# A change to a kernel

A Trainium2 kernel in raw Bass. Each change is traced through the code before it is run; then its result is given, and at the end why.

## The inputs

From the reference program:

~~~python
D_MODEL = 1024
BATCH = 1
SEQ = 1024
DEPTH = 1
DEC_BATCH = 8
DEC_SEQ = 1
PAST_LEN = 2048
PAGE_SIZE = 128
MLA_HEADS = 8
QK_NOPE = 64
QK_ROPE = 32
QK_HEAD = QK_NOPE + QK_ROPE
V_HEAD = 64
Q_LORA = 256
KV_LORA = 256
ROPE_THETA = 10000.0
Q_BLOCK = 128
MLA_SCALE = QK_HEAD ** -0.5
C_CONV = 512
CONV_W = 31
MEM_TOKENS = 256
MEM_HEADS = 4
MEM_HD = 128
MEM_W = MEM_HEADS * MEM_HD
MEM_SCALE = MEM_HD ** -0.5
N_BRANCH = 3
IN_COLS = Q_LORA + KV_LORA + QK_ROPE + 2 * C_CONV + MEM_W + N_BRANCH * D_MODEL
N_EXPERTS = 64
TOP_K = 8
D_EXPERT = 256
D_SHARED = 256
ROUTED_SCALE = 2.5
MOE_BLOCK = 128
EPS = 1e-6
kernel_name = 'mla_conformer_memory_moe_decode_step'
~~~

The reference program's inputs, by name, type and shape:

~~~text
x_prompt: float32 [1, 1024, 1024]
x_sample: float32 [8, 1, 1024]
mem_prompt: float32 [1, 256, 1024]
cache_latent: float32 [1, 160, 128, 256]
cache_krope: float32 [1, 160, 128, 32]
state_conv: float32 [1, 8, 30, 512]
cache_mem_k: float32 [1, 8, 256, 4, 128]
cache_mem_v: float32 [1, 8, 256, 4, 128]
page_table: int32 [8, 16]
g_attn_norm: float32 [1, 1024]
w_in: float32 [1, 1024, 5152]
g_q_lora: float32 [1, 256]
w_uq: float32 [1, 256, 768]
g_q_mla: float32 [1, 96]
g_kv_lora: float32 [1, 256]
w_uk: float32 [1, 256, 8, 64]
w_uv: float32 [1, 256, 8, 64]
g_k_mla: float32 [1, 96]
w_o_mla: float32 [1, 512, 1024]
w_dw: float32 [1, 31, 512]
b_dw: float32 [1, 512]
g_conv_ln: float32 [1, 512]
b_conv_ln: float32 [1, 512]
w_conv_out: float32 [1, 512, 1024]
g_mem_norm: float32 [1, 1024]
w_mem_kv: float32 [1, 1024, 1024]
g_q_mem: float32 [1, 128]
g_k_mem: float32 [1, 128]
w_o_mem: float32 [1, 512, 1024]
w_out: float32 [1, 1024, 1024]
g_ffn_norm: float32 [1, 1024]
w_router: float32 [1, 1024, 64]
b_router: float32 [1, 64]
w_e_gate: float32 [1, 64, 1024, 256]
w_e_up: float32 [1, 64, 1024, 256]
w_e_down: float32 [1, 64, 256, 1024]
w_s_gate: float32 [1, 1024, 256]
w_s_up: float32 [1, 1024, 256]
w_s_down: float32 [1, 256, 1024]
~~~

## The kernel

This version passes the check below. Parts that the changes do not touch are left out, as marked.

~~~python
from contextlib import ExitStack
import numpy as np
import concourse.bass as bass
from concourse import mybir
F32 = mybir.dt.float32
BF16 = mybir.dt.bfloat16
I32 = mybir.dt.int32
ALU = mybir.AluOpType
ACT = mybir.ActivationFunctionType
AX = mybir.AxisListType
P = 128
D = 1024
KD = D // P
SEQ = 1024
NT = SEQ // P
DB = 8
TOK = SEQ + DB
NHEAD, NOPE, ROPE, VH = 8, 64, 32, 64
QH = NOPE + ROPE
LORA = 256
KL = LORA // P
CC = 512
KC = CC // P
CW = 31
HIST = CW - 1
MT = 256
MH, MHD = 4, 128
MW = MH * MHD
PAST = 2048
PAGE = 128
NPAGE = PAST // PAGE
NPHYS = DB * NPAGE + (DB * NPAGE + 3) // 4
NE, TOPK, DE = 64, 8, 256
C_KR = 2 * LORA
C_CONV = C_KR + ROPE
C_QM = C_CONV + 2 * CC
C_GATE = C_QM + MW
EPS = 1e-6
SC_MLA = QH ** -0.5
SC_MEM = MHD ** -0.5
def spread(ap, n, at=1):
    v = ap.unsqueeze(at)
    shape = list(v.shape)
    shape[at] = n
    return v.broadcast_to(shape)
class Core:
    def __init__(self, nc):
        self.nc = nc
        self.stack = ExitStack()
        self.sems = []
    def __enter__(self):
        self.stack.__enter__()
        return self
    def __exit__(self, *a):
        if self.sems and a[0] is None:
            self.nc.clear_and_free_semaphores(self.sems)
            self.nc.all_engine_barrier()
        return self.stack.__exit__(*a)
    def sb(self, name, shape, dt=F32):
        return self.stack.enter_context(self.nc.sbuf_tensor(name, shape, dt))
    def ps(self, name, cols=512, dt=F32):
        return self.stack.enter_context(self.nc.psum_tensor(name, [P, cols], dt))
    def sem(self, name):
        self.sems.append(self.nc.alloc_semaphore(name))
        return self.sems[-1]
    def start_at_one(self, engine, sems, names):
        for name in names.split():
            engine.sem_inc(sems[name], 1)
    def block(self):
        return self.nc.Block()
def stage_constants(nc, a, keep):
    with Core(nc) as c:
        loaded = c.sem("constants_loaded")
        cleared = c.sem("buffers_cleared")
        with c.block() as block:
            @block.sync
            def _(sp):
                sp.dma_start(keep.ident[:, :], a["k_ident"]).then_inc(loaded, 16)
                sp.dma_start(keep.cos[:, :, :], a["k_cos"].rearrange("(t p) c -> p t c", p=P)).then_inc(loaded, 16)
                sp.dma_start(keep.sin[:, :, :], a["k_sin"].rearrange("(t p) c -> p t c", p=P)).then_inc(loaded, 16)
                sp.wait_ge(loaded, 48)
            @block.gpsimd
            def _(pool):
                pool.memset(keep.mhalf[:, :], -0.5).then_inc(cleared, 1)
                pool.wait_ge(cleared, 1)
# ... lines 86 to 91 left out
        hT = c.sb("mem_hT", [P, KD, P])
# ... lines 93 to 98 left out
        kn = c.sb("mem_kn", [P, MH, MHD])
        pT = c.ps("mem_pT", 1024)
        pK = c.ps("mem_pK")
        pV = c.ps("mem_pV")
        x_in, w_in, g_in, next_in = c.sem("mem_x_in"), c.sem("mem_w_in"), c.sem("mem_g_in"), c.sem("mem_next_in")
        squares, mean, rsq = c.sem("mem_squares"), c.sem("mem_mean"), c.sem("mem_rsq")
        h_ready, hT_psum, hT_ready, kv_psum = c.sem("mem_h_ready"), c.sem("mem_hT_psum"), c.sem("mem_hT_ready"), c.sem("mem_kv_psum")
        v_ready, k_scaled, k_ready, kT_psum, kT_ready, stored = (c.sem(n) for n in (
            "mem_v_ready", "mem_k_scaled", "mem_k_ready", "mem_kT_psum", "mem_kT_ready", "mem_stored"))
# ... lines 108 to 129 left out
            def _(act):
                act.wait_ge(x_in, 16)
                for t in range(2):
                    act.activation(junk[:, :], x[:, t, :], ACT.Square, accum_out=ss[:, t:t + 1]).then_inc(squares, 1)
                    act.wait_ge(kv_psum, 2 * t + 2)
                    act.activation(k[:, :], pK[:, :], ACT.Copy).then_inc(squares, 1)
                    act.activation(keep.mv[:, t, :], pV[:, :], ACT.Copy).then_inc(v_ready, 1)
                    act.wait_ge(kT_psum, t + 1)
                    act.activation(keep.mkT[:, :, t * P:(t + 1) * P], pT[:, 0:MW].rearrange("p (h n) -> p h n", h=MH),
                                   ACT.Copy).then_inc(kT_ready, 1)
            @block.gpsimd
            def _(pool):
                for t in range(2):
                    pool.wait_ge(mean, 2 * t + 1)
                    pool.tensor_tensor(rs[:, 0:1], ss[:, 2:3], keep.mhalf[:, 0:1], ALU.pow).then_inc(rsq, 1)
                    pool.wait_ge(mean, 2 * t + 2)
                    pool.tensor_tensor(rs[:, 4:8], ss[:, 4:8], keep.mhalf[:, 0:MH], ALU.pow).then_inc(rsq, 1)
# ... lines 147 to 192 left out
        self.sem, self.base, self.per, self.n = sem, t * per, per, 0
# ... lines 194 to 202 left out
def stage_tokens(nc, a, o, keep):
    SM = 16
    with Core(nc) as c:
        w_lat, w_qm, w_uq, w_uk, w_uv = keep.token_weights
# ... lines 207 to 214 left out
        hT = c.sb("hT_tile", [P, KD, P])
# ... lines 216 to 236 left out
        oT = c.sb("oT_tile", [P, 2, 4 * P])
# ... lines 238 to 246 left out
        pT = c.ps("pT", 1024)
# ... lines 248 to 254 left out
        qn, kn, ckv, kr, qmn = keep.qn, keep.kn, keep.ckv, keep.kr, keep.qmn
# ... lines 256 to 260 left out
        S = {n: c.sem("t_" + n) for n in names}
        LOOPS = range(0, NT - 2, 2)
        VS = 16
        with c.block() as block:
# ... lines 265 to 486 left out
            def _(pe):
                def front(t):
# ... lines 489 to 523 left out
                def attention(t, nk):
# ... lines 525 to 538 left out
                    def scores(i):
                        if i >= 2:
                            pe.wait_ge(S["s_masked"], 1 + NHEAD * t + i - 1)
                        for j in range(0, nk, 4):
                            to = min(j + 4, nk)
# ... lines 544 to 570 left out
                    mm.then_inc(S["moT_psum"], 1)
                for first in LOOPS:
                    with pe.Fori(first, first + 2) as t:
                        front(t)
                        memory(t)
                        attention(t, first + 2)
                for t in (NT - 2, NT - 1):
                    front(t)
# ... lines 579 to 725 stand in the diff
    JH = NPAGE * NHEAD
    MJ = MT // P
    with Core(nc) as c:
        w_uk = c.sb("ws_uk", [P, KL, NHEAD * NOPE])
        w_uv = c.sb("ws_uv", [P, KL, NHEAD * VH])
        w_ukT = c.sb("ws_ukT", [NOPE, NHEAD, KL, P])
        g_k = c.sb("gs_k", [P, QH])
        table = c.sb("pages", [1, DB * NPAGE], I32)
# ... lines 734 to 755 left out
        sq = [c.sb(f"sqs{p}", [P, NHEAD, NOPE]) for p in range(2)]
        ssk = c.sb("ssk", [P, NPAGE, NHEAD])
        sskr = c.sb("sskr", [P, NPAGE])
        half = c.sb("half", [P, JH])
# ... lines 760 to 767 left out
        mkT = c.sb("mkTs", [P, MJ * MH, P])
# ... lines 769 to 776 left out
        pT = c.ps("pTs", 1024)
        pK = [c.ps("pKs0"), c.ps("pKs1")]
        pS, pX, pC, pR = c.ps("pSs"), c.ps("pXs"), c.ps("pCs"), c.ps("pRs")
        S = {n: c.sem("s_" + n) for n in """w_in table_in set_v set_a set_p set_d cleared kr_sq rot_v rot_ready krT_psum krT_ready
# ... lines 781 to 783 left out
        lat_in = [c.sem(f"s_lat_in{p}") for p in range(2)]
        mem_in = [c.sem(f"s_mem_in{p}") for p in range(2)]
        LOADS = 16 * 2 * NPAGE
        with c.block() as block:
            @block.sync
            def _(sp):
                sp.dma_start(table[:, :], a["page_table"].rearrange("(o b) n -> o (b n)", o=1)).then_inc(S["table_in"], 16)
                sp.dma_start(w_uk[:, :, :], a["w_uk"][0].rearrange("(k p) h n -> p k (h n)", p=P)).then_inc(S["w_in"], 16)
                sp.dma_start(w_uv[:, :, :], a["w_uv"][0].rearrange("(k p) h n -> p k (h n)", p=P)).then_inc(S["w_in"], 16)
                sp.dma_start(g_k[:, :], a["g_k_mla"][0].partition_broadcast(P)).then_inc(S["w_in"], 16)
                sp.wait_ge(S["cleared"], 5)
                sp.dma_start(new[0:1, :, 0:LORA], keep.ckv[0:DB, :]).then_inc(S["new_in"], 16)
                sp.wait_ge(S["table_in"], 16)
                with sp.Fori(0, DB // 2) as j:
                    for p in range(2):
                        b = 2 * j + p
                        sp.wait_ge(S["used"], b + 1)
                        for n in range(NPAGE):
                            page = sp.value_load(table[0:1, bass.ds(b * NPAGE + n, 1)], min_val=0, max_val=NPHYS - 1)
                            sp.dma_start(lat[p][:, n, 0:LORA], a["cache_latent"][0][bass.ds(page, 1)].rearrange("o s c -> (o s) c")).then_inc(lat_in[p], 16)
                            sp.dma_start(krp[p][:, n, :], a["cache_krope"][0][bass.ds(page, 1)].rearrange("o s c -> (o s) c")).then_inc(lat_in[p], 16)
                        for dst, name in ((mk, "cache_mem_k"), (mvs, "cache_mem_v")):
                            sp.dma_start(dst[p][:, :, :], a[name][0][bass.ds(b, 1)].rearrange("o (j p) h d -> p (o j) (h d)", p=P)).then_inc(mem_in[p], 16)
            @block.gpsimd
            def _(pool):
                for buf in lat:
                    pool.memset(buf[:, :, LORA:LC], 1.0).then_inc(S["cleared"], 1)
                pool.memset(new[:, :, LORA:LC], 1.0).then_inc(S["cleared"], 1)
                pool.memset(half[:, :], -0.5).then_inc(S["cleared"], 1)
                pool.memset(onesr[:, :], 1.0).then_inc(S["cleared"], 1)
                pool.wait_ge(S["set_v"], 4)
                pool.dma_start(snr[0:1, :, :], sn[:, :]).then_inc(S["set_p"], 16)
                pool.sem_inc(S["used"], 2)
                with pool.Fori(0, DB) as b:
                    for g in range(NG):
                        pool.wait_ge(S["n_ready"], 1 + NG * b + g + 1)
                        if g == 0:
                            pool.wait_ge(S["s_ready"], 1 + 2 * b)
                            pool.sem_inc(S["passed_p"], 1)
                        pool.tensor_tensor(rk[:, 4 * g:4 * g + 4, :], ssk[:, 4 * g:4 * g + 4, :], half[:, 0:4 * NHEAD].rearrange("p (j h) -> p j h", h=NHEAD),
                                           ALU.pow).then_inc(S["r_ready"], 1)
                pool.wait_ge(S["set_p"], 16)
            @block.scalar
            def _(act):
# ... lines 828 to 948 left out
                    v.tensor_tensor(pn[0:1, 0, :], snr[0:1, b, :], mb[0:1, 1, :], ALU.subtract).then_inc(S["centred"], 1)
# ... lines 950 to 968 left out
            def _(pe):
                I = keep.ident
                pe.wait_ge(S["w_in"], 48)
                for half_ in range(2):
                    pe.wait_ge(S["set_a"], half_)
                    for h in range(4):
                        for k in range(KL):
                            at = (h * KL + k) * P
# ... lines 977 to 983 left out
                for i in range(4):
                    for h in range(NHEAD):
                        at = (i * NHEAD + h) * DB
# ... lines 987 to 991 left out
                for k in range(KL):
                    for h in range(NHEAD):
                        at = (k * NHEAD + h) * DB
# ... lines 995 to 1013 left out
                def sequence(j, p, last=False):
# ... lines 1015 to 1017 left out
                    for g in range(NG):
# ... lines 1019 to 1022 left out
                        for i in range(4):
                            n = 4 * g + i
                            if n >= 2:
                                pe.wait_ge(S["sq_ready"], NPAGE * b + n - 1)
# ... lines 1027 to 1052 left out
                    pe.transpose(pX[0:1, 192:192 + MJ * MH], m1[0:MJ * MH, 1:2], I[0:MJ * MH, 0:MJ * MH]).then_inc(S["m1T_psum"], 1)
                    pe.wait_ge(S["m2_ready"], b + 1)
                    pe.matmul(pX[:, 256:272], onesr[0:1, :], m2[0:1, :, :].rearrange("p w h -> p (w h)"), start=True, stop=True).then_inc(S["mb_psum"], 1)
# ... lines 1056 to 1067 left out
                    pe.sem_inc(S["passed"], 1)
# ... lines 1069 to 1074 left out
                        sequence(j, p)
                for p in range(2):
                    sequence(DB // 2 - 1, p, last=p == 1)
                pe.wait_ge(S["ctxT_ready"], 1 + DB)
                for h in range(NHEAD):
                    for k in range(KL):
                        mm = pe.matmul(pK[0][0:DB, h * VH:(h + 1) * VH], ctxT[:, k, h, :], w_uv[:, k, h * VH:(h + 1) * VH], start=k == 0, stop=k == KL - 1)
                mm.then_inc(S["end_psum"], 1)
                pe.wait_ge(S["end_v"], 1)
# ... lines 1084 to 1119 stand in the diff
            def _(act):
                for w in range(2):
# ... lines 1122 to 1172 stand in the diff
GR = 32
NG_E = CAP // GR
GT = -(-(-(-TOK // GR)) // NG_E) * NG_E
ROUND = 12582912.0
def stage_mixer(nc, a, keep):
    NTT = NT + 1
    with Core(nc) as c:
        w_out = c.sb("w_out", [P, KD, D])
        w_r = c.sb("w_router", [P, KD, NE])
# ... lines 1182 to 1185 left out
        before = c.sb("before", [P, P])
        ones = c.sb("ones_f", [P, P])
# ... lines 1188 to 1194 left out
        hT = c.sb("h2T", [P, KD, P])
# ... lines 1196 to 1206 left out
        wt = c.sb("weights", [P, NE])
# ... lines 1208 to 1227 left out
        pX, pT, pD = c.ps("pXf", 1024), c.ps("pTf", 1024), c.ps("pDf", 1024)
        pR, pGU = c.ps("pRf"), c.ps("pGUf")
        w_out_in = [c.sem(f"f_w_out_in{half}") for half in range(2)]
        S = {n: c.sem("f_" + n) for n in """w_in small_in set_p trash_in x_in x_cleared mT_ready x2_psum x2_ready squares
# ... lines 1232 to 1236 left out
        with c.block() as block:
            @block.sync
            def _(sp):
# ... lines 1240 to 1274 left out
            def _(pool):
# ... lines 1276 to 1344 left out
                    v.tensor_scalar(n1[:, :], ss[:, :], 1.0 / D, EPS, ALU.mult, ALU.add).then_inc(S["mean"], 1)
# ... lines 1346 to 1481 left out
def stage_experts(nc, a, o, keep):
    CB = CAP - P
    CQ = D // 4
    W = 4
    Y0 = 3 * W
    with Core(nc) as c:
        wg = [c.sb(f"we_g{p}", [P, KD, DE]) for p in range(W)]
# ... lines 1489 to 1503 left out
        pG = [c.ps(f"pGe{p}") for p in range(2)]
        pU = [c.ps(f"pUe{p}") for p in range(2)]
        pY = [c.ps(f"pYe{i}") for i in range(2)]
        pZ = c.ps("pZe")
        S = {n: c.sem("e_" + n) for n in """table_in rows_ready gi_ready si_ready g_psum u_psum silu_ready h_ready xT_ready y_psum y_act y_vec
            rows_added passed copied""".split()}
# ... lines 1510 to 1530 left out
        with c.block() as block:
# ... lines 1532 to 1586 left out
            def _(act):
# ... lines 1588 to 1610 left out
            def _(v):
                def rows(q):
                    v.wait_ge(S["table_in"], 16 * q + 16)
                    v.wait_ge(S["y_act"], 3 + 3 * NE * q)
                    for i in range(4):
                        at = slice(GR * i, GR * i + GR)
# ... lines 1617 to 1636 left out
                def gate(q, j, r):
                    u = NE * q + W * j + r
                    v.wait_ge(S["silu_ready"], u + 1)
                    v.wait_ge(S["u_psum"], u + 1)
                    v.tensor_tensor(h[r % 2][:, :, :], sg[r % 2][:, :, :], pU[r % 2][:, 0:2 * CAP].rearrange("p (f n) -> p f n", f=2), ALU.mult).then_inc(S["h_ready"], 1)
# ... lines 1642 to 1665 left out
            def _(pe):
                pe.sem_inc(S["y_psum"], Y0)
                def gate_up(q, j, r):
# ... lines 1669 to 1672 left out
                    for dst, w, done in ((pG, wg, "g_psum"), (pU, wu, "u_psum")):
# ... lines 1674 to 1676 left out
                        mm.then_inc(S[done], 1)
                def down(q, j, r):
# ... lines 1679 to 1681 left out
                    for half in range(2):
                        pe.wait_ge(S["y_act"], 3 * u + half + 1)
# ... lines 1684 to 1699 left out
def program(nc, a, o):
    keep = Keep()
    keep.o_dram = nc.dram_tensor("attention_out", [NT, P, 2, 4 * P], F32, kind="Internal").ap()
    keep.h_dram = nc.dram_tensor("tokens_normed", [ROWS, D], F32, kind="Internal").ap()
    keep.acc_dram = nc.dram_tensor("sums", [ROWS, D], F32, kind="Internal").ap()
    keep.table = nc.dram_tensor("slot_records", [GR * NE * GT, 2], F32, kind="Internal").ap()
    with Core(nc) as top:
        keep.ident = top.sb("ident", [P, P])
# ... lines 1708 to 1739 stand in the diff
def constants():
    positions = np.arange((NPAGE + 1) * P)
    positions[PAST:] = PAST
    rates = (10000.0 ** (-np.arange(ROPE // 2, dtype=np.float32) / (ROPE // 2))).astype(np.float32)
    angles = positions.astype(np.float32)[:, None] * rates[None]
    cos, sin = np.cos(angles), np.sin(angles)
    row, column, tile = np.arange(P), np.arange(SEQ), np.arange(NT + 1)
    made = dict(
        ident=np.eye(P),
        cos=np.concatenate([cos, cos], 1),
        sin=np.concatenate([sin, sin], 1),
        mask=np.where(column[None, :] <= column[:, None], 0.0, -1e30),
        before=np.triu(np.ones((P, P)), 1),
# ... lines 1753 to 1782 left out
    for name, (shape, _) in _OUTS.items():
# ... lines 1784 to 1787 left out
~~~

## The check

Each version is built for the chip and then run in the instruction-level simulator with its race detector on. The run must end, and the outputs must be finite and agree with the reference within bounds. A version can fail by a data race, a semaphore race, a deadlock, NaN or inf, wrong values, a read of memory that it has not written, or a refusal by the build. The simulator fills memory that was never written with NaN and refuses most reads of bytes that still belong to an earlier tile. The race detector takes semaphore waits and drains, with what follows from them, as order. Queue order serves between TensorE's matmuls and transposes, except in the row-tile case below; on another engine it does not order a compute instruction's write after an earlier compute instruction's read, whatever the distance. It also counts as data races, when nothing orders them, two engines on one PSUM bank and 32-partition quadrant, reads included; two matmuls from different row tiles of one tiling mode into one bank and quadrant; and two Pool instructions in which different Q7 cores both read or both write the same 16 partitions, the cores being counted from each operand's start partition. A wait on an engine's compute instruction covers its earlier compute instructions. Most reads of SBUF or PSUM bytes last written under another tensor's name are refused, padding included.

## Change 1, to the kernel above

~~~diff
--- before.py
+++ after.py
@@ -579,147 +579,6 @@
                     memory(t)
                     attention(t, NT)
                 front(NT)
-def stage_conv(nc, a, o, keep):
-    GROUPS = ((0, 512), (512, 512), (SEQ, DB))
-    with Core(nc) as c:
-        w = c.sb("w_conv", [P, KD, 2 * CC])
-        taps = c.sb("taps", [P, KC, CW])
-        wrow = c.sb("tap_rows", [CW, CC])
-        b_dw = c.sb("b_dw", [P, KC])
-        g_ln = c.sb("g_ln", [P, KC])
-        b_ln = c.sb("b_ln", [P, KC])
-        sig = c.sb("sig", [P, TOK])
-        hist = c.sb("hist", [P, KC, HIST + SEQ])
-        state = c.sb("state", [120, 2, CC])
-        hist_s = c.sb("hist_s", [P, KC, DB, CW])
-        prod_s = c.sb("prod_s", [P, DB, CW])
-        y = c.sb("y_conv", [P, KC, TOK])
-        mean = c.sb("ln_mean", [P, TOK])
-        ones = c.sb("ones", [P, P])
-        last = c.sb("last_rows", [HIST, CC])
-        last_s = c.sb("last_rows_s", [DB, CC])
-        eps = c.sb("eps", [P, 1])
-        sq = keep.convT
-        pU, pG, pM = c.ps("pU", 1024), c.ps("pG", 1024), c.ps("pM", 1024)
-        pX, pT = c.ps("pX"), c.ps("pTc")
-        w_in = [c.sem(f"c_w_in{i}") for i in range(KC)]
-        S = {n: c.sem("c_" + n) for n in """small_in state_in cleared u_psum sig_ready glu_ready taps_psum taps_ready
-            state_psum state_ready tap conv_s mean_psum mean_ready centred squares var_psum sqrt_ready recip normed
-            conv_ready last_psum last_ready stored state_moved""".split()}
-        with c.block() as block:
-            @block.sync
-            def _(sp):
-                wv = a["w_in"][0].rearrange("(k p) n -> p k n", p=P)
-                sp.dma_start(wrow[:, :], a["w_dw"][0]).then_inc(S["small_in"], 16)
-                for dst, name in ((b_dw, "b_dw"), (g_ln, "g_conv_ln"), (b_ln, "b_conv_ln")):
-                    sp.dma_start(dst[:, :], a[name][0].rearrange("(k p) -> p k", p=P), allow_slow_non_contiguous=True).then_inc(S["small_in"], 16)
-                sp.dma_start(state[:, :, :], a["state_conv"][0].rearrange("(g b) r c -> (b r) g c", g=2)).then_inc(S["state_in"], 16)
-                for i in range(KC):
-                    for part in (i * P, CC + i * P):
-                        sp.dma_start(w[:, :, part:part + P], wv[:, :, C_CONV + part:C_CONV + part + P]).then_inc(w_in[i], 16)
-                sp.dma_start(o["conv_s"][:, 0:HIST - 1, :], a["state_conv"][0][:, 1:HIST, :]).then_inc(S["state_moved"], 16)
-                sp.wait_ge(S["last_ready"], 2)
-                sp.dma_start(o["conv_p"], last[:, :]).then_inc(S["stored"], 16)
-                sp.dma_start(o["conv_s"][:, HIST - 1, :], last_s[:, :]).then_inc(S["stored"], 16)
-                sp.wait_ge(S["stored"], 32)
-                sp.wait_ge(S["state_moved"], 16)
-            @block.gpsimd
-            def _(pool):
-                pool.memset(ones[:, :], 1.0).then_inc(S["cleared"], 1)
-                pool.memset(hist[:, :, 0:HIST], 0.0).then_inc(S["cleared"], 1)
-                pool.memset(eps[:, :], EPS).then_inc(S["cleared"], 1)
-            @block.scalar
-            def _(act):
-                act.wait_ge(S["taps_psum"], 1)
-                act.activation(taps[:, :, :], pT[:, 0:KC * CW].rearrange("p (k n) -> p k n", k=KC), ACT.Copy).then_inc(S["taps_ready"], 1)
-                for g in range(2):
-                    act.wait_ge(S["state_psum"], g + 1)
-                    act.activation(hist_s[:, :, 4 * g:4 * g + 4, 0:HIST],
-                                   pT[:, 0:480].rearrange("p (k b r) -> p k b r", k=KC, b=4), ACT.Copy).then_inc(S["state_ready"], 1)
-                for i in range(KC):
-                    act.wait_ge(S["u_psum"], i + 1)
-                    act.wait_ge(S["glu_ready"], i)
-                    act.activation(sig[:, 0:SEQ], pG[:, :], ACT.Sigmoid)
-                    act.activation(sig[:, SEQ:TOK], pX[:, DB:2 * DB], ACT.Sigmoid).then_inc(S["sig_ready"], 1)
-                act.wait_ge(S["centred"], 1)
-                act.activation(sq[:, :, :], y[:, :, :], ACT.Square).then_inc(S["squares"], 1)
-                act.wait_ge(S["var_psum"], 1)
-                act.activation(mean[:, 0:SEQ], pM[:, :], ACT.Sqrt, scale=1.0 / CC, bias=eps[:, :])
-                act.activation(mean[:, SEQ:TOK], pX[:, 16:16 + DB], ACT.Sqrt, scale=1.0 / CC, bias=eps[:, :]).then_inc(S["sqrt_ready"], 1)
-                for i in range(KC):
-                    act.wait_ge(S["normed"], i + 1)
-                    act.activation(keep.convT[:, i, :], y[:, i, :], ACT.Silu, scale=g_ln[:, i:i + 1], bias=b_ln[:, i:i + 1]).then_inc(S["conv_ready"], 1)
-            @block.vector
-            def _(v):
-                v.wait_ge(S["small_in"], 64)
-                v.wait_ge(S["taps_ready"], 1)
-                v.wait_ge(S["state_ready"], 2)
-                v.wait_ge(S["cleared"], 3)
-                for i in range(KC):
-                    v.wait_ge(S["sig_ready"], i + 1)
-                    v.tensor_tensor(hist[:, i, HIST:], pU[:, :], sig[:, 0:SEQ], ALU.mult)
-                    v.tensor_tensor(hist_s[:, i, :, HIST], pX[:, 0:DB], sig[:, SEQ:TOK], ALU.mult).then_inc(S["glu_ready"], 1)
-                    v.wait_ge(S["glu_ready"], i + 1)
-                    v.tensor_scalar(y[:, i, 0:SEQ], hist[:, i, 0:SEQ], taps[:, i, 0:1], b_dw[:, i:i + 1], ALU.mult, ALU.add).then_inc(S["tap"], 1)
-                    for j in range(1, CW):
-                        v.wait_ge(S["tap"], CW * i + j)
-                        v.scalar_tensor_tensor(y[:, i, 0:SEQ], hist[:, i, j:j + SEQ], taps[:, i, j:j + 1], y[:, i, 0:SEQ],
-                                               ALU.mult, ALU.add).then_inc(S["tap"], 1)
-                    v.tensor_tensor(prod_s[:, :, :], hist_s[:, i, :, :], spread(taps[:, i, :], DB), ALU.mult).then_inc(S["conv_s"], 1)
-                    v.wait_ge(S["conv_s"], 3 * i + 1)
-                    v.tensor_reduce(y[:, i, SEQ:TOK], prod_s[:, :, :], AX.X, ALU.add).then_inc(S["conv_s"], 1)
-                    v.wait_ge(S["conv_s"], 3 * i + 2)
-                    v.tensor_scalar(y[:, i, SEQ:TOK], y[:, i, SEQ:TOK], b_dw[:, i:i + 1], None, ALU.add).then_inc(S["conv_s"], 1)
-                v.wait_ge(S["mean_psum"], 1)
-                v.tensor_scalar(mean[:, 0:SEQ], pM[:, :], -1.0 / CC, None, ALU.mult)
-                v.tensor_scalar(mean[:, SEQ:TOK], pX[:, 0:DB], -1.0 / CC, None, ALU.mult).then_inc(S["mean_ready"], 1)
-                v.wait_ge(S["mean_ready"], 1)
-                v.tensor_tensor(y[:, :, :], y[:, :, :], spread(mean[:, :], KC), ALU.add).then_inc(S["centred"], 1)
-                v.wait_ge(S["sqrt_ready"], 1)
-                v.reciprocal(mean[:, :], mean[:, :]).then_inc(S["recip"], 1)
-                v.wait_ge(S["recip"], 1)
-                for i in range(KC):
-                    v.tensor_tensor(y[:, i, :], y[:, i, :], mean[:, :], ALU.mult).then_inc(S["normed"], 1)
-                v.wait_ge(S["last_psum"], 1)
-                v.tensor_copy(last[:, :], pG[0:HIST, 0:CC]).then_inc(S["last_ready"], 1)
-                v.tensor_copy(last_s[:, :], pG[0:DB, CC:2 * CC]).then_inc(S["last_ready"], 1)
-            @block.tensor
-            def _(pe):
-                pe.wait_ge(S["small_in"], 64)
-                for i in range(KC):
-                    mm = pe.transpose(pT[:, i * CW:(i + 1) * CW], wrow[:, i * P:(i + 1) * P], keep.ident[0:CW, 0:CW])
-                mm.then_inc(S["taps_psum"], 1)
-                pe.wait_ge(S["state_in"], 16)
-                pe.wait_ge(S["taps_ready"], 1)
-                for g in range(2):
-                    pe.wait_ge(S["state_ready"], g)
-                    for i in range(KC):
-                        mm = pe.transpose(pT[:, i * 120:(i + 1) * 120], state[:, g, i * P:(i + 1) * P], keep.ident[0:120, 0:120])
-                    mm.then_inc(S["state_psum"], 1)
-                for i in range(KC):
-                    pe.wait_ge(w_in[i], 32)
-                    pe.wait_ge(S["glu_ready"], i)
-                    for dst, base, xcol in ((pU, 0, 0), (pG, CC, DB)):
-                        for at, n in GROUPS:
-                            out = dst[:, at:at + n] if n == 512 else pX[:, xcol:xcol + n]
-                            for k in range(KD):
-                                mm = pe.matmul(out, w[:, k, base + i * P:base + (i + 1) * P], keep.hT[:, k, at:at + n], start=k == 0, stop=k == KD - 1)
-                    mm.then_inc(S["u_psum"], 1)
-                pe.wait_ge(S["conv_s"], 3 * KC)
-                pe.wait_ge(S["cleared"], 3)
-                for src, done, wait in ((y, "mean_psum", None), (sq, "var_psum", "squares")):
-                    if wait:
-                        pe.wait_ge(S[wait], 1)
-                    for at, n in GROUPS:
-                        out = pM[:, at:at + n] if n == 512 else pX[:, (16 if wait else 0):(16 if wait else 0) + n]
-                        for i in range(KC):
-                            mm = pe.matmul(out, ones[:, :], src[:, i, at:at + n], start=i == 0, stop=i == KC - 1)
-                    mm.then_inc(S[done], 1)
-                for i in range(KC):
-                    pe.transpose(pG[0:HIST, i * P:(i + 1) * P], hist[:, i, SEQ:SEQ + HIST], keep.ident[:, :])
-                for i in range(KC):
-                    mm = pe.transpose(pG[0:DB, CC + i * P:CC + (i + 1) * P], hist_s[:, i, :, HIST], keep.ident[:, :])
-                mm.then_inc(S["last_psum"], 1)
 def stage_sample(nc, a, o, keep):
     LC = LORA + 1
     NG = NPAGE // 4
@@ -1084,36 +943,80 @@
                 for k in range(4):
                     mm = pe.transpose(pX[:, k * DB:(k + 1) * DB], o_s[:, k * P:(k + 1) * P], I8)
                 mm.then_inc(S["end_psum"], 1)
-def stage_merge(nc, a, keep):
-    GROUPS = tuple((i * (TOK // 3), TOK // 3) for i in range(3))
-    NU = 3 * len(GROUPS)
+def stage_merge(nc, a, o, keep):
+    GN = TOK // 3
+    GROUPS = tuple((i * GN, GN) for i in range(3))
+    W = 4
+    NB_GLU, NB_AC, NB_B = KC, 2 * KD, KD
+    U_AC, U_B, U_END = 3 * NB_GLU, 3 * (NB_GLU + NB_AC), 3 * (NB_GLU + NB_AC + NB_B)
+    U_LAST, U_MEAN, U_VAR = U_AC + 12, U_AC + 24, U_AC + 36
+    PROMPT_END = SEQ - 2 * GN
+    NTAP = KC * CW
     with Core(nc) as c:
-        wg = [c.sb(f"w_gate{p}", [P, 3, KD, P]) for p in range(2)]
-        wo = [c.sb(f"w_o{p}", [P, 3, 4, P]) for p in range(2)]
+        ring = [c.sb(f"branch_w{r}", [P, 2 * KD, P]) for r in range(W)]
         oT = c.sb("oT", [P, 2, 4, TOK])
-        sig = c.sb("gate_sig", [P, 3, 512])
-        tmp = c.sb("gated", [P, 512])
+        sig = c.sb("gate_sig", [P, 3, GN])
+        tmp = c.sb("gated", [P, GN])
+        taps = c.sb("taps", [P, KC, CW])
+        wrow = c.sb("tap_rows", [CW, CC])
+        b_dw = c.sb("b_dw", [P, KC])
+        g_ln = c.sb("g_ln", [P, KC])
+        b_ln = c.sb("b_ln", [P, KC])
+        hist = c.sb("hist", [P, KC, HIST + SEQ])
+        hist_s = c.sb("hist_s", [P, KC, DB, CW])
+        prod_s = c.sb("prod_s", [P, DB, CW])
+        y = c.sb("y_conv", [P, KC, TOK])
+        convT = c.sb("convT", [P, KC, TOK])
+        mean = c.sb("ln_mean", [P, TOK])
+        state = convT[0:120, 0:2, 0:CC]
+        ones = c.sb("ones", [P, P])
+        last = c.sb("last_rows", [HIST, CC])
+        last_s = c.sb("last_rows_s", [DB, CC])
+        eps = c.sb("eps", [P, 1])
         pG = [c.ps(f"pGate{i}") for i in range(3)]
-        pY = [c.ps(f"pBranch{i}") for i in range(3)]
-        S = {n: c.sem("m_" + n) for n in "o_in o_sample unit_psum sig_ready unit_used gated".split()}
-        w_in = [c.sem(f"m_w_in{p}") for p in range(2)]
-        w_used = c.sem("m_w_used")
+        pY = [c.ps(f"pBranch{i}") for i in range(2)]
+        pM = c.ps("pM", 1024)
+        pX = c.ps("pSums")
+        pMs = pX[:, 0:2 * DB]
+        S = {n: c.sem("m_" + n) for n in """small_in state_in cleared o_in o_sample unit_psum sig_ready unit_used gated taps_psum taps_ready
+            state_psum state_ready tap conv_s mean_psum mean_ready centred squares var_psum sqrt_ready recip normed conv_ready
+            last_psum last_ready stored state_moved""".split()}
+        w_in = [c.sem(f"m_w_in{r}") for r in range(W)]
+        def columns(name, at, n):
+            return a[name][0].rearrange("(k p) n -> p k n", p=P)[:, :, at:at + n]
         with c.block() as block:
             @block.sync
             def _(sp):
-                def weights(j, p):
-                    cc = 2 * j + p
-                    sp.wait_ge(w_used, cc + 1)
-                    for g in range(3):
-                        sp.dma_start(wg[p][:, g, :, :], a["w_in"][0][:, C_GATE + g * D:C_GATE + (g + 1) * D].rearrange("(k p) n -> p k n", p=P)[:, :, bass.ds(cc * P, P)]).then_inc(w_in[p], 16)
-                    for g, name in enumerate(("w_o_mla", "w_conv_out", "w_o_mem")):
-                        sp.dma_start(wo[p][:, g, :, :], a[name][0].rearrange("(k p) n -> p k n", p=P)[:, :, bass.ds(cc * P, P)]).then_inc(w_in[p], 16)
-                with sp.Fori(0, KD // 2) as j:
-                    for p in range(2):
-                        weights(j, p)
+                def weights(b, parts):
+                    if b >= W:
+                        sp.wait_ge(S["unit_psum"], 3 * (b - W) + 3)
+                    at = 0
+                    for name, col, rows in parts:
+                        sp.dma_start(ring[b % W][:, at:at + rows, :], columns(name, col, P)).then_inc(w_in[b % W], 16)
+                        at += rows
+                for i in range(NB_GLU):
+                    weights(i, (("w_in", C_CONV + i * P, KD), ("w_in", C_CONV + CC + i * P, KD)))
+                    if i == 0:
+                        sp.dma_start(wrow[:, :], a["w_dw"][0]).then_inc(S["small_in"], 16)
+                        for dst, name in ((b_dw, "b_dw"), (g_ln, "g_conv_ln"), (b_ln, "b_conv_ln")):
+                            sp.dma_start(dst[:, :], a[name][0].rearrange("(k p) -> p k", p=P), allow_slow_non_contiguous=True).then_inc(S["small_in"], 16)
+                        sp.dma_start(state, a["state_conv"][0].rearrange("(g b) r c -> (b r) g c", g=2)).then_inc(S["state_in"], 16)
+                sp.dma_start(o["conv_s"][:, 0:HIST - 1, :], a["state_conv"][0][:, 1:HIST, :]).then_inc(S["state_moved"], 16)
+                for cc in range(KD):
+                    weights(NB_GLU + 2 * cc, (("w_in", C_GATE + cc * P, KD), ("w_o_mla", cc * P, 4)))
+                    weights(NB_GLU + 2 * cc + 1, (("w_in", C_GATE + 2 * D + cc * P, KD), ("w_o_mem", cc * P, 4)))
+                sp.wait_ge(S["last_ready"], 2)
+                sp.dma_start(o["conv_p"], last[:, :]).then_inc(S["stored"], 16)
+                sp.dma_start(o["conv_s"][:, HIST - 1, :], last_s[:, :]).then_inc(S["stored"], 16)
+                for cc in range(KD):
+                    weights(NB_GLU + NB_AC + cc, (("w_in", C_GATE + D + cc * P, KD), ("w_conv_out", cc * P, 4)))
+                sp.wait_ge(S["stored"], 32)
+                sp.wait_ge(S["state_moved"], 16)
             @block.gpsimd
             def _(pool):
-                pool.sem_inc(w_used, 2)
+                pool.memset(ones[:, :], 1.0).then_inc(S["cleared"], 1)
+                pool.memset(hist[:, :, 0:HIST], 0.0).then_inc(S["cleared"], 1)
+                pool.memset(eps[:, :], EPS).then_inc(S["cleared"], 1)
                 pool.tensor_copy(oT[:, 0, :, SEQ:TOK], keep.oT_s[:, :, :]).then_inc(S["o_sample"], 1)
                 pool.tensor_copy(oT[:, 1, :, SEQ:TOK], keep.moT_s[:, :, :]).then_inc(S["o_sample"], 1)
             @block.scalar
@@ -1122,51 +1025,166 @@
                     for k in range(4):
                         act.dma_start(oT[:, w, k, 0:SEQ].rearrange("p (t n) -> p t n", t=NT),
                                       keep.o_dram[:, :, w, k * P:(k + 1) * P].rearrange("t p n -> p t n")).then_inc(S["o_in"], 16)
-                c.start_at_one(act, S, "gated")
-                with act.Fori(0, KD // 2) as j:
-                    for p in range(2):
-                        for u in range(NU):
-                            n = GROUPS[u // 3][1]
-                            act.wait_ge(S["unit_psum"], NU * (2 * j + p) + u + 1)
-                            act.activation(sig[:, u % 3, 0:n], pG[u % 3][:, 0:n], ACT.Sigmoid).then_inc(S["sig_ready"], 1)
+                act.sem_inc(S["gated"], 1)
+                act.wait_ge(S["taps_psum"], 1)
+                act.activation(taps[:, :, :], pM[:, 0:KC * CW].rearrange("p (k n) -> p k n", k=KC), ACT.Copy).then_inc(S["taps_ready"], 1)
+                for g in range(2):
+                    act.wait_ge(S["state_psum"], g + 1)
+                    act.activation(hist_s[:, :, 4 * g:4 * g + 4, 0:HIST],
+                                   pM[:, 512:992].rearrange("p (k b r) -> p k b r", k=KC, b=4), ACT.Copy).then_inc(S["state_ready"], 1)
+                for u in range(U_END):
+                    act.wait_ge(S["unit_psum"], u + 1)
+                    act.activation(sig[:, u % 3, :], pG[u % 3][:, 0:GN], ACT.Sigmoid).then_inc(S["sig_ready"], 1)
+                    if u == U_MEAN + 2:
+                        act.wait_ge(S["centred"], 1)
+                        act.activation(convT[:, :, :], y[:, :, :], ACT.Square).then_inc(S["squares"], 1)
+                    if u == U_VAR:
+                        act.wait_ge(S["var_psum"], 1)
+                        act.activation(mean[:, 0:SEQ], pM[:, :], ACT.Sqrt, scale=1.0 / CC, bias=eps[:, :])
+                        act.activation(mean[:, SEQ:TOK], pMs[:, DB:2 * DB], ACT.Sqrt, scale=1.0 / CC, bias=eps[:, :]).then_inc(S["sqrt_ready"], 1)
+                    if U_VAR + 2 <= u < U_VAR + 2 + KC:
+                        i = u - U_VAR - 2
+                        act.wait_ge(S["normed"], i + 1)
+                        act.activation(convT[:, i, :], y[:, i, :], ACT.Silu, scale=g_ln[:, i:i + 1], bias=b_ln[:, i:i + 1]).then_inc(S["conv_ready"], 1)
             @block.vector
             def _(v):
                 v.sem_inc(S["unit_used"], 3)
-                with v.Fori(0, KD // 2) as j:
-                    for p in range(2):
-                        cc = 2 * j + p
-                        for u in range(NU):
-                            at, n = GROUPS[u // 3]
-                            merged = keep.mergedT[:, cc, at:at + n]
-                            done = 2 * 3 * cc + 2 * (u // 3)
-                            v.wait_ge(S["sig_ready"], NU * cc + u + 1)
-                            if u % 3 == 0:
-                                v.tensor_tensor(merged, sig[:, 0, 0:n], pY[0][:, 0:n], ALU.mult).then_inc(S["unit_used"], 1)
-                                continue
-                            v.wait_ge(S["gated"], 1 + done + u % 3 - 1)
-                            v.tensor_tensor(tmp[:, 0:n], sig[:, u % 3, 0:n], pY[u % 3][:, 0:n], ALU.mult).then_inc(S["unit_used"], 1)
-                            v.wait_ge(S["unit_used"], 3 + NU * cc + u + 1)
-                            v.tensor_tensor(merged, merged, tmp[:, 0:n], ALU.add).then_inc(S["gated"], 1)
+                v.wait_ge(S["small_in"], 64)
+                v.wait_ge(S["taps_ready"], 1)
+                v.wait_ge(S["state_ready"], 2)
+                v.wait_ge(S["cleared"], 3)
+                def conv(first, to):
+                    for n in range(first, min(to, NTAP)):
+                        i, j = divmod(n, CW)
+                        if j == 0:
+                            v.wait_ge(S["unit_used"], 3 + 3 * i + 3)
+                            v.tensor_scalar(y[:, i, 0:SEQ], hist[:, i, 0:SEQ], taps[:, i, 0:1], b_dw[:, i:i + 1], ALU.mult, ALU.add).then_inc(S["tap"], 1)
+                            continue
+                        v.wait_ge(S["tap"], n)
+                        v.scalar_tensor_tensor(y[:, i, 0:SEQ], hist[:, i, j:j + SEQ], taps[:, i, j:j + 1], y[:, i, 0:SEQ],
+                                               ALU.mult, ALU.add).then_inc(S["tap"], 1)
+                        if j == CW - 1:
+                            v.tensor_tensor(prod_s[:, :, :], hist_s[:, i, :, :], spread(taps[:, i, :], DB), ALU.mult).then_inc(S["conv_s"], 1)
+                            v.wait_ge(S["conv_s"], 3 * i + 1)
+                            v.tensor_reduce(y[:, i, SEQ:TOK], prod_s[:, :, :], AX.X, ALU.add).then_inc(S["conv_s"], 1)
+                            v.wait_ge(S["conv_s"], 3 * i + 2)
+                            v.tensor_scalar(y[:, i, SEQ:TOK], y[:, i, SEQ:TOK], b_dw[:, i:i + 1], None, ALU.add).then_inc(S["conv_s"], 1)
+                done = 0
+                for u in range(U_AC):
+                    i, g = divmod(u, 3)
+                    v.wait_ge(S["sig_ready"], u + 1)
+                    if g < 2:
+                        v.tensor_tensor(hist[:, i, HIST + g * GN:HIST + (g + 1) * GN], pY[u % 2][:, 0:GN], sig[:, g, :], ALU.mult).then_inc(S["unit_used"], 1)
+                    else:
+                        v.tensor_tensor(hist[:, i, HIST + 2 * GN:], pY[u % 2][:, 0:PROMPT_END], sig[:, g, 0:PROMPT_END], ALU.mult)
+                        v.tensor_tensor(hist_s[:, i, :, HIST], pY[u % 2][:, PROMPT_END:GN], sig[:, g, PROMPT_END:GN], ALU.mult).then_inc(S["unit_used"], 1)
+                    if u >= 2:
+                        conv(done, done + 6)
+                        done += 6
+                def merge(u, cc, first):
+                    g = u % 3
+                    at, n = GROUPS[g]
+                    merged = keep.mergedT[:, cc, at:at + n]
+                    v.wait_ge(S["sig_ready"], u + 1)
+                    if first:
+                        v.tensor_tensor(merged, sig[:, g, :], pY[u % 2][:, 0:n], ALU.mult).then_inc(S["unit_used"], 1)
+                        return 0
+                    v.wait_ge(S["unit_used"], 3 + u - 2)
+                    v.wait_ge(S["gated"], 1 + merges)
+                    v.tensor_tensor(tmp[:, :], sig[:, g, :], pY[u % 2][:, 0:n], ALU.mult).then_inc(S["unit_used"], 1)
+                    v.wait_ge(S["unit_used"], 3 + u + 1)
+                    v.tensor_tensor(merged, merged, tmp[:, :], ALU.add).then_inc(S["gated"], 1)
+                    return 1
+                merges = 0
+                for u in range(U_AC, U_B):
+                    b = u // 3 - NB_GLU
+                    merges += merge(u, b // 2, b % 2 == 0)
+                    conv(done, done + 4)
+                    done += 4
+                    if u == U_LAST + 1:
+                        v.wait_ge(S["last_psum"], 1)
+                        v.tensor_copy(last[:, :], pM[0:HIST, 0:CC]).then_inc(S["last_ready"], 1)
+                        v.tensor_copy(last_s[:, :], pM[0:DB, CC:2 * CC]).then_inc(S["last_ready"], 1)
+                    if u == U_MEAN + 1:
+                        v.wait_ge(S["mean_psum"], 1)
+                        v.tensor_scalar(mean[:, 0:SEQ], pM[:, :], -1.0 / CC, None, ALU.mult)
+                        v.tensor_scalar(mean[:, SEQ:TOK], pMs[:, 0:DB], -1.0 / CC, None, ALU.mult).then_inc(S["mean_ready"], 1)
+                        v.wait_ge(S["mean_ready"], 1)
+                        v.tensor_tensor(y[:, :, :], y[:, :, :], spread(mean[:, :], KC), ALU.add).then_inc(S["centred"], 1)
+                    if u == U_VAR:
+                        v.wait_ge(S["sqrt_ready"], 1)
+                        v.reciprocal(mean[:, :], mean[:, :]).then_inc(S["recip"], 1)
+                        v.wait_ge(S["recip"], 1)
+                    if U_VAR + 1 <= u < U_VAR + 1 + KC:
+                        i = u - U_VAR - 1
+                        v.tensor_tensor(y[:, i, :], y[:, i, :], mean[:, :], ALU.mult).then_inc(S["normed"], 1)
+                assert done >= NTAP
+                for u in range(U_B, U_END):
+                    merges += merge(u, u // 3 - NB_GLU - NB_AC, False)
             @block.tensor
             def _(pe):
-                branch = (lambda at, n, k: oT[:, 0, k, at:at + n], lambda at, n, k: keep.convT[:, k, at:at + n], lambda at, n, k: oT[:, 1, k, at:at + n])
-                with pe.Fori(0, KD // 2) as j:
-                    for p in range(2):
-                        pe.wait_ge(w_in[p], 96 * j + 96)
-                        for u in range(NU):
-                            at, n = GROUPS[u // 3]
-                            g = u % 3
-                            pe.wait_ge(S["unit_used"], NU * (2 * j + p) + u + 1)
+                pe.wait_ge(S["small_in"], 64)
+                for i in range(KC):
+                    mm = pe.transpose(pM[:, i * CW:(i + 1) * CW], wrow[:, i * P:(i + 1) * P], keep.ident[0:CW, 0:CW])
+                mm.then_inc(S["taps_psum"], 1)
+                pe.wait_ge(S["state_in"], 16)
+                for g in range(2):
+                    pe.wait_ge(S["state_ready"], g)
+                    for i in range(KC):
+                        mm = pe.transpose(pM[:, 512 + i * 120:512 + (i + 1) * 120], state[:, g, i * P:(i + 1) * P], keep.ident[0:120, 0:120])
+                    mm.then_inc(S["state_psum"], 1)
+                for i in range(NB_GLU):
+                    pe.wait_ge(w_in[i], 32)
+                    for g, (at, n) in enumerate(GROUPS):
+                        u = 3 * i + g
+                        for out, half, free in ((pG[g], KD, u + 1), (pY[u % 2], 0, u + 2)):
+                            pe.wait_ge(S["unit_used"], free)
                             for k in range(KD):
-                                pe.matmul(pG[g][:, 0:n], wg[p][:, g, k, :], keep.hT[:, k, at:at + n], start=k == 0, stop=k == KD - 1)
-                            if u == 0:
-                                pe.wait_ge(S["o_in"], 128)
-                                pe.wait_ge(S["o_sample"], 2)
-                            for k in range(4):
-                                mm = pe.matmul(pY[g][:, 0:n], wo[p][:, g, k, :], branch[g](at, n, k), start=k == 0, stop=k == 3)
-                            mm.then_inc(S["unit_psum"], 1)
-                        pe.wait_ge(S["unit_psum"], NU * (2 * j + p) + NU)
-                        pe.sem_inc(w_used, 1)
+                                mm = pe.matmul(out[:, 0:n], ring[i][:, half + k, :], keep.hT[:, k, at:at + n], start=k == 0, stop=k == KD - 1)
+                        mm.then_inc(S["unit_psum"], 1)
+                def block_of(first, r, branch):
+                    for g, (at, n) in enumerate(GROUPS):
+                        u = first + g
+                        pe.wait_ge(S["unit_used"], u + 1)
+                        for k in range(KD):
+                            pe.matmul(pG[g][:, 0:n], ring[r][:, k, :], keep.hT[:, k, at:at + n], start=k == 0, stop=k == KD - 1)
+                        pe.wait_ge(S["unit_used"], u + 2)
+                        for k in range(4):
+                            mm = pe.matmul(pY[u % 2][:, 0:n], ring[r][:, KD + k, :], branch[:, k, at:at + n], start=k == 0, stop=k == 3)
+                        mm.then_inc(S["unit_psum"], 1)
+                def sums(src, col):
+                    for at in (0, 512):
+                        for i in range(KC):
+                            pe.matmul(pM[:, at:at + 512], ones[:, :], src[:, i, at:at + 512], start=i == 0, stop=i == KC - 1)
+                    for i in range(KC):
+                        mm = pe.matmul(pMs[:, col:col + DB], ones[:, :], src[:, i, SEQ:TOK], start=i == 0, stop=i == KC - 1)
+                    return mm
+                pe.wait_ge(S["o_in"], 128)
+                pe.wait_ge(S["o_sample"], 2)
+                for j in range(NB_AC // W):
+                    for r in range(W):
+                        pe.wait_ge(w_in[r], 32 * j + 64)
+                        block_of(U_AC + 3 * (W * j + r), r, oT[:, r % 2, :, :])
+                    if j == 0:
+                        for i in range(KC):
+                            pe.transpose(pM[0:HIST, i * P:(i + 1) * P], hist[:, i, SEQ:SEQ + HIST], keep.ident[:, :])
+                        for i in range(KC):
+                            mm = pe.transpose(pM[0:DB, CC + i * P:CC + (i + 1) * P], hist_s[:, i, :, HIST], keep.ident[:, :])
+                        mm.then_inc(S["last_psum"], 1)
+                    if j == 1:
+                        pe.wait_ge(S["last_ready"], 2)
+                        pe.wait_ge(S["conv_s"], 3 * KC)
+                        pe.wait_ge(S["cleared"], 3)
+                        sums(y, 0).then_inc(S["mean_psum"], 1)
+                    if j == 2:
+                        pe.wait_ge(S["mean_ready"], 1)
+                        pe.wait_ge(S["squares"], 1)
+                        sums(convT, DB).then_inc(S["var_psum"], 1)
+                pe.wait_ge(S["conv_ready"], KC)
+                for j in range(NB_B // W):
+                    for r in range(W):
+                        pe.wait_ge(w_in[r], 32 * (NB_AC // W + j) + 64)
+                        block_of(U_B + 3 * (W * j + r), r, convT)
 CAP = 192
 TRASH = CAP
 ROWS = TOK + TRASH
@@ -1708,32 +1726,31 @@
         keep.mhalf = top.sb("minus_half", [P, 16])
         keep.mergedT = top.sb("mergedT", [P, KD, TOK])
         with Core(nc) as mid:
-            keep.cos = mid.sb("cos", [P, NPAGE + 1, ROPE])
-            keep.sin = mid.sb("sin", [P, NPAGE + 1, ROPE])
             keep.hT = mid.sb("hT", [P, KD, TOK])
-            keep.mv = mid.sb("mv", [P, MT // P, MW])
-            keep.mkT = mid.sb("mkT", [P, MH, MT])
-            keep.qn = mid.sb("qn", [P, NHEAD * QH])
-            keep.kn = mid.sb("kn", [P, NHEAD * QH])
-            keep.ckv = mid.sb("ckv", [P, LORA])
-            keep.kr = mid.sb("kr", [P, ROPE])
-            keep.qmn = mid.sb("qmn", [P, MW])
-            stage_constants(nc, a, keep)
-            with Core(nc) as front:
-                keep.token_weights = (
-                    front.sb("w_lat", [P, KD, C_CONV]),
-                    front.sb("w_qm", [P, KD, MW]),
-                    front.sb("w_uq", [P, KL, NHEAD * QH]),
-                    front.sb("w_uk", [P, KL, NHEAD * NOPE]),
-                    front.sb("w_uv", [P, KL, NHEAD * VH]))
-                stage_memory(nc, a, o, keep)
-                stage_tokens(nc, a, o, keep)
-            keep.convT = mid.sb("convT", [P, KC, TOK])
-            stage_conv(nc, a, o, keep)
             keep.oT_s = mid.sb("oT_s", [P, 4, DB])
             keep.moT_s = mid.sb("moT_s", [P, MH, DB])
-            stage_sample(nc, a, o, keep)
-            stage_merge(nc, a, keep)
+            with Core(nc) as att:
+                keep.cos = att.sb("cos", [P, NPAGE + 1, ROPE])
+                keep.sin = att.sb("sin", [P, NPAGE + 1, ROPE])
+                keep.mv = att.sb("mv", [P, MT // P, MW])
+                keep.mkT = att.sb("mkT", [P, MH, MT])
+                keep.qn = att.sb("qn", [P, NHEAD * QH])
+                keep.kn = att.sb("kn", [P, NHEAD * QH])
+                keep.ckv = att.sb("ckv", [P, LORA])
+                keep.kr = att.sb("kr", [P, ROPE])
+                keep.qmn = att.sb("qmn", [P, MW])
+                stage_constants(nc, a, keep)
+                with Core(nc) as front:
+                    keep.token_weights = (
+                        front.sb("w_lat", [P, KD, C_CONV]),
+                        front.sb("w_qm", [P, KD, MW]),
+                        front.sb("w_uq", [P, KL, NHEAD * QH]),
+                        front.sb("w_uk", [P, KL, NHEAD * NOPE]),
+                        front.sb("w_uv", [P, KL, NHEAD * VH]))
+                    stage_memory(nc, a, o, keep)
+                    stage_tokens(nc, a, o, keep)
+                stage_sample(nc, a, o, keep)
+            stage_merge(nc, a, o, keep)
         keep.passes = top.sb("passes", [1, 1], I32)
         stage_mixer(nc, a, keep)
         stage_experts(nc, a, o, keep)
~~~

### Trace

1. Hunks in order.
   - Hunk 1 removes `stage_conv` with its PSUM tensors, semaphores and buffers.
   - Hunk 2 rewrites `stage_merge` up to its pool block: four `ring` slots, the conv buffers, a local `convT` with `state` a view of it, PSUM `pG` x3, `pY` x2, `pM` 1024 and `pX`, and one list of semaphores.
   - Hunk 3 rewrites its act, vector and PE streams as units u = 0..83.
   - Hunk 4 moves cos, sin, mv and others into `att`, allocates `oT_s` and `moT_s` earlier, and passes `o`.

2. Constants. TOK = 1032, GN = 344, PROMPT_END = 1024 - 688 = 336. U_AC = 12, U_B = 60, U_END = 84, U_LAST = 24, U_MEAN = 36, U_VAR = 48, NTAP = 124. PSUM banks: 3 + 2 + 2 + 1 = 8, which fits the eight that the Trainium skill's PSUM page gives.

3. SBUF in merge, bytes per partition: ring 32768, oT 33024, sig 4128, tmp 1376, taps 496, wrow 2048, three small 48, hist 16864, hist_s 3968, prod_s 992, y 16512, convT 16512, mean 4128, ones 512, last 2048 twice, eps 4: about 137.5 KB. With hT and mergedT (33024 each), the oT_s pair (256), ident and mhalf, the sum is about 204.4 KB against about 212,800 bytes usable. Over 8 KB remain. `stage_tokens` gains 256 bytes; its total lies in omitted lines.

4. Do the moved lifetimes break a reader? `stage_sample(nc, a, o, keep)` is still inside `att`, so cos, sin, ckv and kn live there. Of the kept tensors merge reads only hT, oT_s, moT_s, mergedT, ident and o_dram, all still live. `att` has no semaphores, so its exit issues no barrier, but the sample stage's `__exit__` does, before merge reuses the bytes.

5. Ring fills. Block b uses slot b % 4, with two DMAs of 16 each. GLU waits 32. AC block 4+4j+r waits `32 * j + 64`: j=0 is fill 2 (64), j=3 is fill 5 (160). B waits 32*(4+j)+64: j=0 is fill 6 (192), j=1 is fill 7 (224). Each is the full sum. Refill waits `3 * (b - W) + 3`; for b=4 that is unit_psum 3, block 0 finished; for b=27, 72, block 23 finished. No two fills of one slot are in flight. Could the sync queue stick at `last_ready`? That is produced at vector unit 25, needing blocks only up to 8, already issued.

6. Unit pipeline. PE waits u+1 for pG[g] and u+2 for pY[u%2], with 3 preset. u=0: 1 and 2 met. u=2: 4 needs unit 0 consumed, the previous user of pY[0]. u=3: 4 for pG[0], unit 0 consumed. u=83: 84 and 85 mean units 0..80 and 0..81. Scalar writes sig[u%3] after unit_psum u+1, hence after unit u-3 was consumed. Scalar's read of pG[u%3] precedes vector's `sig_ready` wait, so PE's overwrite follows it.

7. Startup in pM. Taps go to bank 0 (columns 0..123), state to bank 1 (512..991), so scalar's bank-0 read may overlap the state transposes. g=1 waits state_ready 1. The state view is loaded under convT's own name, 120 partitions, and waits state_in 16. Later pM use by PE follows unit_used >= 4, whose increment vector makes only after taps_ready and state_ready 2.

8. GLU. Slot rows 8..15 hold C_CONV+CC, the gate, into pG; rows 0..7 go to pY. For g=2, hist[:, i, 718:] is 336 wide, matching 0:336; the eight sample columns fill hist_s[..., 30]. Each product has one PSUM input.

9. Taps. u=2 runs n=0..5 and waits unit_used 6, which is 3 plus units 0..2, already issued. n=31 falls at u=7 and needs 9, units 0..5. u=12 starts at n=60; n=62 needs 12, n=93 needs 15; all met. n=123 runs at u=27. `tap >= n` counts exactly n earlier taps, ordering each in-place update. prod_s reuse follows `conv_s` 3i+2, so the reduction has read it. Could self-ordering have been lost for y's sample columns? conv_s 3i+2 precedes the bias add, and the last add is covered in step 11.

10. Merge. u=15 is not first: `3 + u - 2` = 16 means units 0..12 done, the write of the same group. `gated >= 1 + merges` starts at 1 from scalar, and `merges += merge(...)` changes merges only after the call. It covers the previous add, so tmp is free and, for B, merged is settled. `3 + u + 1` orders the product before the add. Even blocks use oT[:,0] with w_o_mla, odd blocks oT[:,1] with w_o_mem and gate 2D, and B uses gate D with convT: the old pairing.

11. Last rows, mean and variance.
    - After unit 23 PE transposes hist into pM; PE has waited unit_used 25, beyond GLU unit 11. Vector reads both at u=25.
    - After unit 35 PE waits last_ready 2, conv_s 12 and cleared 3, then sums y. Conv_s 12 arrives at u=27, needing only unit 27, so no cycle. Vector takes the mean at u=37; mean_psum orders its y overwrite after PE's reads and, through PE, after the last bias add.
    - Scalar at u=38 waits centred and squares into convT; the state transposes were covered by state_psum 2.
    - After unit 47 PE waits mean_ready and squares, so pM and pX are free.

12. Normalisation. Scalar at u=48 waits var_psum and writes mean; vector's last mean read preceded centred. eps reaches it through PE's cleared wait. Vector at u=48 waits sqrt_ready after sig_ready 49, which scalar gives first. y rewrites at u=49..52 follow Square, since sqrt_ready covers earlier scalar work. Scalar Silu at u=50..53 waits normed 1..4, given at 49..52. var_psum also frees convT from PE's reads. PE waits conv_ready 4 after unit 59, so scalar has all it needs.

13. End. Outstanding DMAs: w_in, o_in, small_in, state_in, stored 32 and state_moved 16 all have full waits. Pool instructions all start at partition 0, and its oT columns 1024..1031 are disjoint from the loaded ones. Is `gated` met by mixed increments? Its first vector wait is 1, before any vector increment, so only scalar's serves it.

14. Weighing. No fault was found. The riskiest access is convT serving as state, squares and Silu output; `act.wait_ge(S["var_psum"], 1)` and `pe.wait_ge(S["conv_ready"], KC)` close its reuse. The remaining doubt is the unprinted space in `stage_tokens`. The version is expected to pass.

Verdict before the run: it passes the check (chance of passing: 86 in 100).

### Result

The version passed the check. It also gave the right result on a Trainium2 chip.

## Why change 1 passed

A near version failed with a data race:

~~~text
PsumBankConflict: PSUM bank conflict (core 0): PE WRITE(pBranch0) and the earlier DVE READ(pBranch0) both use PSUM bank 3, partitions 0-31, and nothing orders them: the earlier instruction is DVE instruction #1081 and engine PE is only synchronized with DVE instructions through #1080.
Prior Instruction I-6877 : DVE TensorTensor wait:S[m_gated]>=10 out=[dt.float32@gated_set:[[344, 128], [1, 344]]] in=[dt.float32@gate_sig_set:[[1032, 128], [1, 344]], dt.float32@pBranch0_set:[[512, 128], [1, 344]]] op=AluOpType.mult  update:S[m_unit_used]++1
[cut]
~~~

From that version to this one (the hunks that bear on the fault; one other is left out):

~~~diff
--- before.py
+++ after.py
@@ -975,7 +975,8 @@
         eps = c.sb("eps", [P, 1])
         pG = [c.ps(f"pGate{i}") for i in range(3)]
-        pY = [c.ps(f"pBranch{i}") for i in range(3)]
+        pY = [c.ps(f"pBranch{i}") for i in range(2)]
         pM = c.ps("pM", 1024)
-        pMs = pY[0][:, 352:352 + 2 * DB]
+        pX = c.ps("pSums")
+        pMs = pX[:, 0:2 * DB]
         S = {n: c.sem("m_" + n) for n in """small_in state_in cleared o_in o_sample unit_psum sig_ready unit_used gated taps_psum taps_ready
             state_psum state_ready tap conv_s mean_psum mean_ready centred squares var_psum sqrt_ready recip normed conv_ready
@@ -1087,9 +1088,9 @@
                     v.wait_ge(S["sig_ready"], u + 1)
                     if first:
-                        v.tensor_tensor(merged, sig[:, g, :], pY[g][:, 0:n], ALU.mult).then_inc(S["unit_used"], 1)
+                        v.tensor_tensor(merged, sig[:, g, :], pY[u % 2][:, 0:n], ALU.mult).then_inc(S["unit_used"], 1)
                         return 0
                     v.wait_ge(S["unit_used"], 3 + u - 2)
                     v.wait_ge(S["gated"], 1 + merges)
-                    v.tensor_tensor(tmp[:, :], sig[:, g, :], pY[g][:, 0:n], ALU.mult).then_inc(S["unit_used"], 1)
+                    v.tensor_tensor(tmp[:, :], sig[:, g, :], pY[u % 2][:, 0:n], ALU.mult).then_inc(S["unit_used"], 1)
                     v.wait_ge(S["unit_used"], 3 + u + 1)
                     v.tensor_tensor(merged, merged, tmp[:, :], ALU.add).then_inc(S["gated"], 1)
@@ -1136,16 +1137,19 @@
                     pe.wait_ge(w_in[i], 32)
                     for g, (at, n) in enumerate(GROUPS):
-                        pe.wait_ge(S["unit_used"], 3 * i + g + 1)
-                        for out, half in ((pY[g], 0), (pG[g], KD)):
+                        u = 3 * i + g
+                        for out, half, free in ((pG[g], KD, u + 1), (pY[u % 2], 0, u + 2)):
+                            pe.wait_ge(S["unit_used"], free)
                             for k in range(KD):
                                 mm = pe.matmul(out[:, 0:n], ring[i][:, half + k, :], keep.hT[:, k, at:at + n], start=k == 0, stop=k == KD - 1)
                         mm.then_inc(S["unit_psum"], 1)
-                def block_of(u, r, branch):
+                def block_of(first, r, branch):
                     for g, (at, n) in enumerate(GROUPS):
-                        pe.wait_ge(S["unit_used"], u + g + 1)
+                        u = first + g
+                        pe.wait_ge(S["unit_used"], u + 1)
                         for k in range(KD):
                             pe.matmul(pG[g][:, 0:n], ring[r][:, k, :], keep.hT[:, k, at:at + n], start=k == 0, stop=k == KD - 1)
+                        pe.wait_ge(S["unit_used"], u + 2)
                         for k in range(4):
-                            mm = pe.matmul(pY[g][:, 0:n], ring[r][:, KD + k, :], branch[:, k, at:at + n], start=k == 0, stop=k == 3)
+                            mm = pe.matmul(pY[u % 2][:, 0:n], ring[r][:, KD + k, :], branch[:, k, at:at + n], start=k == 0, stop=k == 3)
                         mm.then_inc(S["unit_psum"], 1)
                 def sums(src, col):
~~~

The place that could break most easily is the sample-column sum that PE issues between branch units. After unit 35, `sums(y, 0)` writes `pMs`. In the present version the latest `unit_used` wait is 37, which covers units 0..33. The other waits on vector there, `last_ready` and `conv_s`, are given at units 25 and 27. Units 34 and 35 may still be read from `pY[0]` and `pY[1]`. The sum is safe because `pX = c.ps("pSums")` gives it its own bank, with no reader before `mean_psum`.

In the near version `pMs = pY[0][:, 352:352 + 2 * DB]` shared pBranch0's bank. I-6877 waits `m_gated` >= 10, so nine merges precede it: it is unit 33, reading `pY[0]`. PE's last `unit_used` wait there was 36, units 0..32, one short. That matches DVE #1081 against #1080. The message does not print the PE instruction; it is likely the `pMs` matmul, since unit 36 would wait for 37. The columns are disjoint, but the message and the PSUM skill page count by bank and quadrant.

The new bank leaves `pY` two, eight in all. The rotation is kept by `pe.wait_ge(S["unit_used"], u + 2)`: with three preset it means units 0..u-2, the last reader of `pY[u % 2]`.

The trace in hindsight. Step 6 decided most: its waits 84 and 85 for unit 83 do mean units 0..80 and 0..81. Step 2's eight banks leave `pX` a bank of its own, but step 11 called `pX` free only for the variance sum; it never asked which `pY` reads were open when the first sum is written, which is where the near version broke. Step 3 left the `stage_tokens` space total to omitted lines; the build settles that doubt. Step 14 named `convT` as the riskiest access, and its two closing lines hold.

To carry over. When matmuls for a side sum are slipped between units of a rotating PSUM pipeline, count what PE's last consumer wait covers, and check that the sum's bank, not just its columns, has no reader beyond that count.
